# A change to a kernel

A Trainium2 kernel in raw Bass. Each change is traced through the code before it is run; then its result is given, and at the end why.

## The inputs

From the reference program:

~~~python
D_MODEL = 2048
BATCH = 1
SEQ = 256
DEPTH = 1
N_MEM = 256
NORM_EPS = 1e-6
NEG_INF = -1e30
A_HEADS = 12
A_KV_HEADS = 4
A_HEAD_DIM = 64
A_WIDTH = A_HEADS * A_HEAD_DIM
A_KV_WIDTH = A_KV_HEADS * A_HEAD_DIM
WINDOW = 128
BLOCK = 128
ROPE_THETA = 10000.0
R_HEADS = 12
R_HEAD_DIM = 64
R_WIDTH = R_HEADS * R_HEAD_DIM
DECAY_LORA = 64
ICLR_LORA = 64
N_DIR = 2
GN_EPS = 64e-5
R_SHIFT_WIDTH = 3 * R_WIDTH + N_DIR * DECAY_LORA + N_DIR * ICLR_LORA
X_HEADS = 4
X_HEAD_DIM = 128
X_WIDTH = X_HEADS * X_HEAD_DIM
N_BRANCH = 3
IN_WIDTH = (2 * A_WIDTH + 2 * A_KV_WIDTH + R_SHIFT_WIDTH + R_WIDTH
            + 2 * X_WIDTH + N_BRANCH * D_MODEL)
_first_inputs = first_inputs
_narrow_inputs = first_inputs
N_META = 16
POOL_WIDTH = D_MODEL
POOL_WINDOWS = (2, 4, 8, 16)
POOL_GROUPS = len(POOL_WINDOWS)
POOL_GROUP_DIM = POOL_WIDTH // POOL_GROUPS
LRU_WIDTH = D_MODEL
LRU_HEAD_DIM = 256
LRU_HEADS = LRU_WIDTH // LRU_HEAD_DIM
CONV_WIDTH = 4
LRU_C = 8.0
D_FF = 4 * D_MODEL
def setup_inputs(seed=0):
    out = dict(first_inputs(seed))
    for name, value in second_inputs(seed + 1).items():
        if name != "x":
            out[name + "_2"] = value
    for name, value in third_inputs(seed + 2).items():
        if name != "x":
            out[name + "_3"] = value
    return out
def setup_inputs(seed=0):
    import zlib
    import numpy as np
    out = dict(_drawn_inputs(seed))
    spreads = {}
    factors = {'meta_tokens_2': 8.0,
     'norm1_g_2': 8.0,
     'w_in_2': 3.139,
     'pool_w_2': 3.396,
     'pool_scale_2': 8.0,
     'conv_w_2': 64.0,
     'conv_b_2': 64.0,
     'gate_a_w_2': 64.0,
     'gate_a_b_2': 64.0,
     'gate_x_w_2': 64.0,
     'gate_x_b_2': 64.0,
     'lru_lambda_2': 64.0,
     'w_out_2': 3.13,
     'norm2_g_2': 64.0,
     'ln1_b_3': 2.698}
    for name, (base, spread) in spreads.items():
        noise = np.random.default_rng([zlib.crc32(name.encode()), seed]).standard_normal(out[name].shape)
        drawn = base * np.exp(spread * noise) if base else spread * noise
        out[name] = __import__('jax').numpy.asarray(drawn.astype(out[name].dtype))
    for name, factor in factors.items():
        out[name] = (out[name] * factor).astype(out[name].dtype)
    return out
~~~

## The kernel

This version passes the check below. Parts that the changes do not touch are left out, as marked.

~~~python
import numpy as np
import concourse.bass as bass
from concourse import mybir
from contextlib import ExitStack
P = 128
D = 2048
KT = D // P
T = 256
META = 16
TM = META + T
NB = T // P
HALF = KT // 2
# ... lines 13 to 15 left out
A_T = A_HEADS * HD // P
# ... lines 17 to 19 left out
CH = 64
NCH = T // CH
# ... lines 22 to 30 left out
FF_GROUPS = 4
# ... lines 32 to 50 left out
    N_TILES += _n
COUNT = dict(STREAM)
PAD = 0
N_UNITS = 2 * (N_TILES + PAD)
SHIFT_T = 3 * PAIRS + 2
ATTN_FIRST = 4
ATTN_BEFORE = 6
ATTN_UNITS = [[("silu", u if u < A_T else A_T + PAIRS + u - A_T), ("shift", ATTN_BEFORE + u)]
              + ([("shift", ATTN_BEFORE + A_T + X_T + u)] if ATTN_BEFORE + A_T + X_T + u < SHIFT_T else []) for u in range(A_T + X_T)]
ATTN_TILES = [("shift", k) for k in range(ATTN_BEFORE)] + [x for unit in ATTN_UNITS for x in unit]
BESIDE = 1 + 3
# ... lines 62 to 68 stand in the diff
RAW_BANK = (4, 5, 6, 7, 2, 3)
FOLDED, HALVED = ("gpool", "gelu", "conv3"), ("wout1", "wout2", "wout3")
PLAIN_BANKS, PLAIN_AHEAD = 6, 4
CENTRED = {5: (0, 1), 6: (2, 3), 7: (4, 5), 8: (6, 7), 9: (8,), 10: (9, 10), 11: (11,), 12: (12,), 13: (13,), 14: (14,)}
OWN = POOL_T
OWN_ORDER = [(0, j) for j in range(POOL_T)] + [
    x for g in range(1, 4) for x in [(g, 0), (g - 1, OWN), (g, 1), (g, 2), (g, 3)]] + [(3, OWN)]
PARAMS = [("mem_norm_g", 16), ("norm_g", 16), ("mu", 20), ("k_k", 6), ("k_a", 6), ("r_k", 6),
          ("w0", 12), ("a0", 12), ("ln_w", 6), ("ln_b", 6), ("gate_b", 48), ("q_g", 1), ("k_g", 1),
          ("xq_g", 1), ("xk_g", 1), ("sink", 24), ("norm1_g", 16), ("pool_scale", 16),
          ("conv_w2", 64), ("conv_b2", 16), ("gate_a_b", 16), ("gate_x_b", 16), ("lam", 16),
# ... lines 80 to 86 left out
CONSTS = [("ident", 128), ("ones", 128), ("bdones", 128), ("rot", 128), ("istack", 64),
# ... lines 88 to 95 left out
def constants():
    f = np.float32
    i = np.arange(P)
    head, s = i // CH, i % CH
# ... lines 100 to 114 left out
    incl = same & (s[:, None] <= s[None, :])
    c = np.arange(CH)[None, :]
    up, lo = s[:, None] < c, s[:, None] > c
    levels = [(s[:, None] >> (l + 1) == c >> (l + 1)) & (s[:, None] >> l != c >> l) for l in range(LEVELS)]
    t = np.arange(T)
    table = {
        "ident": np.eye(P), "ones": np.ones((P, P)), "bdones": same, "rot": rot,
        "istack": (s[:, None] == np.arange(CH)[None, :]), "cos": cos, "sin": sin,
        "amask": amask.reshape(P, NB * T), "incl_up": incl, "head_up": up, "head_lo": lo,
        "head_up_incl": s[:, None] <= c, "head_lo_incl": s[:, None] >= c, "first_up": up & levels[0],
        "first_lo": lo & levels[0], "levels": np.concatenate(levels, 1),
        "run_up": np.tile(t % CH != 0, (P, 1)), "run_lo": np.tile(t % CH != CH - 1, (P, 1)),
    }
    return np.ascontiguousarray(np.concatenate([table[n].astype(f) for n, _ in CONSTS], 1))
class Steps:
    def __init__(self, sem, names, before=0):
        self.sem, self.names, self.before = sem, list(names), before
        self.place = {n: k for k, n in enumerate(self.names)}
        assert len(self.place) == len(self.names), "a step's name stands twice"
        self.cursor = 0
    def at(self, name, it=None):
        n = self.before + self.place[name] + 1
        return n if it is None else it * len(self.names) + n
    def done(self, ins, name):
        assert self.names[self.cursor % len(self.names)] == name, (name, self.names[self.cursor % len(self.names)])
        self.cursor += 1
        ins.then_inc(self.sem, 1)
def need(eng, steps, name, it=None):
    eng.wait_ge(steps.sem, steps.at(name, it))
class Tile:
    def __init__(self, first, t, loops=()):
        self.first, self.t, self.loops = first, t, tuple(loops)
# ... lines 147 to 154 left out
    def later(self):
        return Tile(self.first, self.t + RING // 2, self.loops)
# ... lines 157 to 163 left out
    first = FIRST[phase] if first is None else first
# ... lines 165 to 174 left out
def build(nc, stream, consts, params, w2, a2, wgu, memT, xT, metaT, out):
# ... lines 176 to 179 left out
    with ctx:
# ... lines 181 to 186 left out
        def at(name, offset, shape, dtype=F):
            size = 4 * int(np.prod(shape[1:]))
            assert offset + size <= slab, (name, offset + size - slab)
            return nc.alloc_sbuf_tensor_at(name, list(shape), dtype, offset=base + offset)
# ... lines 191 to 211 left out
        def halves_added(v, phase, tile, ins, dst, bank, out_sem):
            ins.then_inc(half_out, 1)
# ... lines 214 to 221 left out
        def split_hi(act, tile, units=(0, 1)):
            if not tile.loops and tile.first + tile.t >= N_TILES + PAD:
                return
            for k in units:
                slot = (2 * tile.parity + k) % RING
                g = tile.first + tile.t
                act.wait_ge(raw_in[slot], tile.sum(16 * (g // 2 + 1), 8))
                if not tile.start:
                    act.wait_ge(units_used, tile.units(k + 1 - RING))
                nc.scalar.activation(w_hi[:, slot], raw[:, slot], ACT.Copy).then_inc(hi_ready, 1)
# ... lines 232 to 241 left out
        def product(dst, moving, slot, j, kt, first, last, n=T):
# ... lines 243 to 247 left out
        def both(moving, kt):
            if moving.shape[-1] == T:
                return moving[:, kt].rearrange("p a t -> p (a t)")
            return moving[:, kt, :, TM - T:]
        def wide_tile(pe, tile, moving, before=None):
# ... lines 253 to 299 left out
        class Norm:
# ... lines 301 to 307 left out
            def act_tile(self, act, kt):
                nc.scalar.activation(self.dst[:, kt, 0], self.src[:, kt], ACT.Identity, scale=col(self.g, kt)).then_inc(self.hi, 1)
# ... lines 310 to 315 left out
            def pool_tile(self, pool, kt):
                pool.wait_ge(self.sums, kt * 2 + 1)
                nc.gpsimd.tensor_tensor(self.sq[:], self.src[:, kt], self.src[:, kt], ALU.mult).then_inc(self.sums, 1)
# ... lines 319 to 326 left out
            def act_square(self, act, kt, squares, squared):
                nc.scalar.activation(squares[:, kt], self.src[:, kt], ACT.Square).then_inc(squared, 1)
# ... lines 329 to 401 left out
        def dve_scaled_phase(v, phase, norm, dst, out_sem, hooks=None, late=None, peel=1):
# ... lines 403 to 424 left out
        def act_func_phase(act, phase, tmp, pre_sem, dst, func, out_sem, hooks=None):
# ... lines 426 to 561 left out
        def dve_normed(v, first, last, name):
            need(v, at_v, f"rstd{last // 2 - 1}")
            for k, ((buf, c), g) in list(enumerate(zip(at_src, at_g)))[first:last]:
                ins = nc.vector.scalar_tensor_tensor(buf[:, c], buf[:, c], col(g, 0), rs_at[:, k], ALU.mult, ALU.mult)
            at_v.done(ins, name)
        def act_attn(act):
# ... lines 568 to 577 left out
            def exps(u):
# ... lines 579 to 581 left out
                for n in range(len(heads(u))):
                    src = sc[u % 2][:, n] if u < A_T else sc_bank(u, 0)[:, T * n:T * n + T]
# ... lines 584 to 697 left out
        def dve_attn(v):
            dve_beside(v, range(ATTN_FIRST))
            def soft(u):
                nb = len(heads(u))
                if u < A_T:
# ... lines 703 to 705 left out
                    mask = const("amask").rearrange("p (b k) -> p b k", b=NB)
# ... lines 707 to 711 left out
                    need(v, at_v, f"mask{u}")
# ... lines 713 to 772 left out
        v_tok = [at("v_tok0", B + 130 * K + 32, [P, NCH, CH]), at("v_tok1", 48 * K + 4 * N_CONST, [P, NCH, CH])]
        decay = [at(f"decay{d}", o, [P, NCH, CH + 1]) for d, o in enumerate((49 * K + 4 * N_CONST, B + 129 * K))]
        ends = [[at(f"ends{d}_{q}", B + 60 * K + 64 * (2 * d + q), [P, NCH, 1]) for q in range(2)] for d in range(2)]
        LASTING = ("abd", "rbd", "brt", "btok", "kv", "nkatv", "u")
        BEFORE = {"e3": "u", "th": "nkatv", "s": "kv", "ad": "btok", "bb": "brt", "kat": "kv", "krt": "nkatv"}
        FLAT = ("e3", "th", "s", "ad", "bb", "kd")
        pairs_of = []
        for d in range(2):
            o = B + 82 * K + 20 * K * d
            passing = {n: o + K * k for k, n in enumerate(("bbd", "kbd", "mt", "tm", "x", "kd"))}
            for q in range(2):
                place = dict(passing)
                place.update({n: o + K * ((13, 6)[q] + k) for k, n in enumerate(LASTING)})
                place.update({n: place[m] for n, m in BEFORE.items()})
# ... lines 787 to 792 stand in the diff
        def dirs_of(p):
            return [pairs_of[2 * d + p % 2] for d in range(2)]
        keep = [at("gate0", B + 122 * K, [P, PAIRS, T]), at("gate1", B + 48 * K, [P, PAIRS, T]), rkv[:, PAIRS:2 * PAIRS]]
        gate_kept = sem("gate_kept")
        nrm_kk = at("nrm_kk", B + 48 * K, [P, PAIRS, T])
        THIRDS = range(3)
        KK_UNITS = [A_T - 1 + b for b in THIRDS]
        kk_a = Steps(sem("kk_step_act"), ["sq0", "root0", "sq1", "sq2", "tanh", "root1", "root2"])
        kk_v = Steps(sem("kk_step_dve"), ["half", "max0", "inv0", "max1", "inv1", "kk0", "max2", "inv2", "kk1", "kk2"])
        kk_p = Steps(sem("kk_step_pe"), [f"stat{b}" for b in THIRDS])
        def third(ap, b):
            return ap[:, 2 * b:2 * b + 2]
# ... lines 805 to 825 left out
            kk_v.done(nc.vector.reciprocal(third(nrm_kk, b), third(nrm_kk, b)), f"inv{b}")
        def dve_kk_normed(v, b):
            need(v, kk_v, f"inv{b}")
            for p in (2 * b, 2 * b + 1):
                last = nc.vector.scalar_tensor_tensor(kkn[:, p], rkv[:, PAIRS + p], col("k_k", p), nrm_kk[:, p], ALU.mult, ALU.mult)
            kk_v.done(last, f"kk{b}")
        LV = range(1, LEVELS)
        ST = range(NCH)
        D2 = range(2)
        rw_o = Steps(sem("rwkv_pool"), [f"{n}{d}" for d in D2 for n in ("kbd", "rbd")]
                     + [f"{n}{d}" for d in D2 for n in (("t1_", "ml1_", "u0_", "u1_") if d == 0 else ("t1_", "ml1_"))]
# ... lines 837 to 843 stand in the diff
        rw_a = Steps(sem("rwkv_act"), [f"{n}{d}" for d in D2 for n in ("thw", "tha")] + ["vtok0", "vtok1"]
# ... lines 845 to 851 stand in the diff
        HOPS = [("SA", 0)] + [x for s in ST[1:] for x in (("S", s - 1), ("W", s), ("SA", s))] + [("S", NCH - 1)]
        def made(kinds):
            return [f"{n}{s}_{d}" for kind, s in HOPS for n, s, ds in kinds(kind, s) for d in ds]
        st_v = Steps(kk_v.sem, before=len(kk_v.names), names=made(lambda kind, s: {
            "S": [("S", s, D2)] if s < NCH - 1 else [("Y", "", D2)],
            "W": [("W", s, D2)] + ([("G", s, D2)] if s < NCH - 1 else []), "SA": []}[kind]))
        st_a = Steps(kk_a.sem, before=len(kk_a.names), names=made(lambda kind, s: [("SA", s, D2)] if kind == "SA" else []))
        st_p = Steps(kk_p.sem, before=len(kk_p.names), names=made(lambda kind, s: [(kind, s, D2)] if (kind, s) != HOPS[-1] else [("Y", "", (1, 0))]))
        def step_bank(p, d):
            return banks[d] if p < PAIRS - 1 else bank_of(d, 0)
        def out_bank(p, d):
            return banks[d] if p < PAIRS - 1 else bank_of(d, 1)
        tanh_warm = at("tanh_warm", 62 * K + 2016, [P, 1])
        warm_zero, warmed = sem("warm_zero"), sem("warmed")
        def bank_of(d, k):
            return banks[2 + 3 * d + k]
        def pair_tile(p, j):
            return Tile(FIRST["rwkv"], j, ((p, BESIDE),))
        def dve_pair_gate(v, p, j):
            tile = pair_tile(p, j)
# ... lines 872 to 874 left out
        def dve_pair_tile(v, p, j):
            dve_pair_gate(v, p, j)
            split_lo(v, pair_tile(p, j).later())
        def pe_pair_tiles(pe, p):
            taken = [0]
            def go(n):
                for k in range(taken[0], taken[0] + n):
                    tile, kt = pair_tile(p, k // KT), k % KT
                    if kt == 0:
                        if p > 0 or k >= 2 * KT:
                            pe.wait_ge(gate_kept, p * BESIDE + k // KT - 1)
                        elif k == KT:
                            pe.wait_ge(shift_copied, SHIFT_T)
                    if kt % HALF == 0:
                        pe.wait_ge(lo_ready, tile.units(kt // HALF + 1))
                    last = product(banks[tile.parity][:, 0:T], hx, (2 * tile.parity + kt // HALF) % RING, kt % HALF, kt, kt == 0, kt == KT - 1)
                    if kt % HALF == HALF - 1:
                        last.then_inc(units_used, 1)
                taken[0] += n
                assert taken[0] <= BESIDE * KT
            return go
        def chunks(ap):
            return ap.rearrange("p (c t) -> p c t", c=NCH)
        def four(ap):
            return ap.unsqueeze(1).broadcast_to([P, NCH, CH])
        def value_part(bank, k):
            return bank[:, T * k:T * k + T].rearrange("p (c i) -> p c i", c=NCH)
        def level(l):
            return four(const("levels")[:, CH * l:CH * l + CH])
        def halves():
            return [slice(CH * h, CH * h + CH) for h in range(2)]
        def chunk_of(d, s):
            return s if d == 0 else NCH - 1 - s
        def pool_rwkv(pool):
            need(pool, at_p, f"pv{A_T + X_T - 1}")
            pool.wait_ge(agate_out, A_T + X_T)
            for p in range(PAIRS):
                dirs = dirs_of(p)
                for d, w in enumerate(dirs):
                    need(pool, rw_v, f"kd{d}", p)
                    need(pool, rw_a, f"e3{d}", p)
                    rw_o.done(nc.gpsimd.tensor_tensor(w["kbd"][:], chunks(w["kd"][:]), chunks(w["e3"][:]), ALU.mult), f"kbd{d}")
                    rw_o.done(nc.gpsimd.tensor_tensor(w["rbd"][:], chunks(rkv[:, p]), w["e1"], ALU.mult), f"rbd{d}")
                ident = four(const("istack"))
                for d, w in enumerate(dirs):
                    need(pool, rw_v, f"m{d}", p)
                    rw_o.done(nc.gpsimd.tensor_tensor(w["tm"][:], w["tm"][:], ident, ALU.add), f"t1_{d}")
                    rw_o.done(nc.gpsimd.tensor_tensor(w["ml1"][:], w["mt"][:], level(1), ALU.mult), f"ml1_{d}")
                    if d == 0:
                        rw_o.done(nc.gpsimd.tensor_tensor(w["u"][:], w["mt"][:], level(0), ALU.mult), f"u0_{d}")
                        need(pool, rw_o, f"u0_{d}", p)
                        rw_o.done(nc.gpsimd.tensor_tensor(w["u"][:], w["u"][:], ident, ALU.add), f"u1_{d}")
                for l in LV[1:]:
                    for d, w in enumerate(dirs):
                        if l == 2:
                            need(pool, rw_a, f"ktok{d}", p)
                        elif l == 3:
                            need(pool, rw_p, f"kv{d}", p)
                        else:
                            need(pool, rw_p, f"X{l - 2}_{d}", p)
                        rw_o.done(nc.gpsimd.tensor_tensor(w[f"ml{l}"][:], w["mt"][:], level(l), ALU.mult), f"ml{l}_{d}")
                    if l == 2:
                        u = dirs[1]["u"]
                        need(pool, rw_v, "u0_1", p)
                        rw_o.done(nc.gpsimd.tensor_tensor(u[:], u[:], ident, ALU.add), "u1_1")
        def act_rwkv(act):
            need(act, kk_v, "half")
            act.wait_ge(shift_step, 3 * SHIFT_T)
            def hop(p, n):
                kind, s = HOPS[n]
                if p >= 0 and kind == "SA":
                    for d, w in enumerate(dirs_of(p)):
                        need(act, st_p, f"SA{s}_{d}", p)
                        st_a.done(nc.scalar.activation(w["nkatv"][:, chunk_of(d, s)], step_bank(p, d)[:, 0:CH], ACT.Copy), f"SA{s}_{d}")
            def pair(p, between):
                dirs, last = dirs_of(p), p == PAIRS - 1
                nc.scalar.activation(tanh_warm[:], tanh_warm[:], ACT.Tanh).then_inc(warmed, 1)
                for d, w in enumerate(dirs):
                    need(act, rw_p, f"zw{d}", p)
                    rw_a.done(nc.scalar.activation(w["th"][:], bank_of(d, 0)[:, 0:T], ACT.Tanh, scale=0.5,
                                                   bias=hw_sb[:, bass.ds(p + PAIRS * d, 1)]), f"thw{d}")
                    need(act, rw_p, f"za{d}", p)
                    rw_a.done(nc.scalar.activation(w["ad"][:], bank_of(d, 1)[:, 0:T], ACT.Tanh, scale=0.5,
                                                   bias=hw_sb[:, bass.ds(p + (2 + d) * PAIRS, 1)]), f"tha{d}")
                need(act, rw_p, "vtok0", p)
                rw_a.done(nc.scalar.activation(v_tok[0][:], value_part(bank_of(0, 2), 0), ACT.Copy), "vtok0")
                need(act, rw_p, "vtok1", p)
                rw_a.done(nc.scalar.activation(v_tok[1][:], value_part(bank_of(1, 2), 0), ACT.Copy), "vtok1")
                split_hi(act, pair_tile(p, 0).later(), (0,))
                for d, w in enumerate(dirs):
                    need(act, rw_v, f"s{d}", p)
                    rw_a.done(nc.scalar.activation(w["e1"], chunks(w["s"][:]), ACT.Exp, scale=-HALF_DECAY), f"e1{d}")
                    rw_a.done(nc.scalar.activation(w["e3"][:], w["s"][:], ACT.Exp, scale=HALF_DECAY), f"e3{d}")
                split_hi(act, pair_tile(p, 0).later(), (1,))
                split_hi(act, pair_tile(p, 1).later(), (0,))
                if not last:
# ... lines 971 to 978 stand in the diff
                for d, w in enumerate(dirs):
                    rw_a.done(nc.scalar.activation(w["ends"][:], w["end"], ACT.Copy), f"end{d}")
# ... lines 981 to 987 stand in the diff
                        need(act, rw_p, f"X{l}_{d}", p)
                        if l > 1:
                            need(act, rw_p, f"U{l - 1}_{d}", p)
                        rw_a.done(nc.scalar.activation(w["x"][:], value_part(bank_of(d, 1), 0), ACT.Copy), f"X{l}_{d}")
                        hop(p - 1, 2 * (l - 1) + d)
                    between(f"level{l}")
                if not last:
                    split_hi(act, pair_tile(p, 3).later(), (1,))
            for p in range(PAIRS - 1):
                pair(p, lambda place: None)
            p = PAIRS - 1
            pair(p, lambda place: act_gn_early(act, place))
            for n, (kind, s) in enumerate(HOPS):
                hop(p, n)
                if kind == "SA":
                    act_gn_early(act, f"step{s}")
                    if s == 1:
                        split_hi(act, pair_tile(p, 2).later(), (1,))
            split_hi(act, pair_tile(p, 3).later())
            need(act, st_p, "Y_1", p)
            need(act, st_v, "Y_1", p)
        def dve_rwkv(v):
            need(v, kk_v, "kk2")
            for d in D2:
                nc.vector.memset(decay[d][:, :, CH * d:CH * d + 1], 1.0).then_inc(warm_zero, 1)
            v.wait_ge(warm_zero, 3)
            def hop(p, n):
# ... lines 1015 to 1017 left out
                if kind == "S" and s < NCH - 1:
                    for d, w in enumerate(dirs):
                        c = chunk_of(d, s)
                        need(v, rw_a, f"end{d}", p)
# ... lines 1022 to 1024 left out
                        st_v.done(nc.vector.scalar_tensor_tensor(w["kv"][:, c], step_bank(p, d)[:, 0:CH], w["ends"][:, c], w["kv"][:, c],
                                                                 ALU.mult, ALU.add), f"S{s}_{d}")
                if kind == "W":
                    for d, w in enumerate(dirs):
                        c = chunk_of(d, s)
                        need(v, st_p, f"W{s}_{d}", p)
                        st_v.done(nc.vector.tensor_tensor(w["nkatv"][:, c], w["nkatv"][:, c], step_bank(p, d)[:, 0:CH], ALU.subtract), f"W{s}_{d}")
# ... lines 1032 to 1036 left out
                if kind == "S" and s == NCH - 1:
                    for d in D2:
# ... lines 1039 to 1041 left out
                        st_v.done(nc.vector.tensor_tensor(yall[:, p], yall[:, p], value_part(out_bank(p, d), 0), ALU.add), f"Y_{d}")
            def pair(p, between):
                dirs, ending = dirs_of(p), p == PAIRS - 1
                if p > 0:
                    split_lo(v, pair_tile(p - 1, 3).later())
                for d, w in enumerate(dirs):
                    run = const("run_up" if d == 0 else "run_lo")
                    turn = (lambda ap: ap) if d == 0 else (lambda ap: ap[:, ::-1])
                    need(v, rw_a, f"thw{d}", p)
                    rw_v.done(nc.vector.tensor_scalar(w["th"][:], w["th"][:], 1.0, None, ALU.add), f"u{d}")
                    need(v, rw_v, f"u{d}", p)
                    rw_v.done(nc.vector.tensor_tensor_scan(turn(w["s"][:]), turn(run), turn(w["th"][:]), 0.0, ALU.mult, ALU.add), f"s{d}")
                split_lo(v, pair_tile(p, 0).later(), (0,))
                for d, w in enumerate(dirs):
                    need(v, rw_a, f"tha{d}", p)
                    rw_v.done(nc.vector.tensor_scalar(w["ad"][:], w["ad"][:], 0.5, 0.5, ALU.mult, ALU.add), f"ad{d}")
                    need(v, rw_v, f"ad{d}", p)
                    rw_v.done(nc.vector.tensor_tensor(w["bb"][:], kkn[:, p], w["ad"][:], ALU.mult), f"bb{d}")
                    rw_v.done(nc.vector.tensor_scalar(w["kd"][:], w["ad"][:], 1.0, col("k_a", p), ALU.subtract, ALU.mult), f"t{d}")
                    need(v, rw_v, f"t{d}", p)
                    rw_v.done(nc.vector.scalar_tensor_tensor(w["kd"][:], w["kd"][:], 1.0, rkv[:, PAIRS + p], ALU.add, ALU.mult), f"kd{d}")
                dve_pair_gate(v, p, 0)
                for d, w in enumerate(dirs):
                    need(v, rw_a, f"e3{d}", p)
                    rw_v.done(nc.vector.tensor_tensor(w["abd"][:], chunks(kkn[:, p]), w["e2"], ALU.mult), f"abd{d}")
                    rw_v.done(nc.vector.tensor_tensor(w["bbd"][:], chunks(w["bb"][:]), chunks(w["e3"][:]), ALU.mult), f"bbd{d}")
                split_lo(v, pair_tile(p, 0).later(), (1,))
                ks = dirs[0]["kd"]
                need(v, rw_o, "rbd1", p)
                rw_v.done(nc.vector.tensor_tensor(ks[:], ks[:], dirs[1]["kd"][:], ALU.add), "ks")
                need(v, rw_v, "ks", p)
                rw_v.done(nc.vector.tensor_scalar(ks[:], ks[:], col("r_k", p), None, ALU.mult), "ksr")
                need(v, rw_v, "ksr", p)
                rw_v.done(nc.vector.tensor_tensor(rkv[:, p], rkv[:, p], ks[:], ALU.mult), "q")
                split_lo(v, pair_tile(p, 1).later(), (0,))
                if not ending:
                    dve_pair_gate(v, p, 1)
# ... lines 1079 to 1094 stand in the diff
                    dve_pair_gate(v, p, 2)
                    split_lo(v, pair_tile(p, 2).later(), (0,))
                for d, w in enumerate(dirs):
                    need(v, rw_p, f"krtv{d}", p)
                    rw_v.done(nc.vector.tensor_scalar(w["nkatv"][:], value_part(bank_of(d, 0), 0), -1.0, None, ALU.mult), f"nkatv{d}")
                    part = value_part(bank_of(d, 0), 1)
                    if d == 0:
                        last = nc.vector.tensor_scalar(yall[:, p], part, 1.0, None, ALU.mult)
                    else:
                        need(v, rw_v, "krtv0", p)
                        last = nc.vector.tensor_tensor(yall[:, p], yall[:, p], part, ALU.add)
                    rw_v.done(last, f"krtv{d}")
                need(v, rw_p, "u0_1", p)
                rw_v.done(nc.vector.scalar_tensor_tensor(dirs[1]["u"][:], value_part(bank_of(1, 2), 0), -1.0, four(const("first_lo")),
                                                         ALU.mult, ALU.mult), "u0_1")
                split_lo(v, pair_tile(p, 2).later(), (0,) if ending else (1,))
                dve_pair_gate(v, p, 2 if ending else 3)
                for d, w in enumerate(dirs):
                    need(v, rw_p, f"kv{d}", p)
                    rw_v.done(nc.vector.tensor_tensor(w["kv"][:], value_part(bank_of(d, 0), 0), w["end"].broadcast_to([P, NCH, CH]), ALU.mult), f"kv{d}")
                def grow(name, l, d, dst, k):
                    need(v, rw_p, f"{name}{l}_{d}", p)
                    rw_v.done(nc.vector.tensor_tensor(dirs[d][dst][:], dirs[d][dst][:], value_part(bank_of(d, k), 0), ALU.add), f"{name}{l}_{d}")
                for l in LV:
                    if l > 1:
                        grow("T", l - 1, 1, "tm", 0)
# ... lines 1121 to 1123 left out
                    if l < LEVELS - 1:
                        grow("T", l, 0, "tm", 0)
# ... lines 1126 to 1130 left out
            for p in range(PAIRS - 1):
                pair(p, lambda place: None)
            p = PAIRS - 1
            pair(p, lambda place: dve_gn_early(v, place))
            for n, (kind, s) in enumerate(HOPS):
                hop(p, n)
                if kind == "SA":
                    dve_gn_early(v, f"step{s}")
                    if s == 2:
                        split_lo(v, pair_tile(p, 2).later(), (1,))
        def pe_rwkv(pe):
            pe.wait_ge(agate_pre, A_T + X_T)
            pe.wait_ge(in_lora, 48)
            for p in range(PAIRS):
                go = pe_pair_tiles(pe, p)
                def heads2(out, lhs, rhs, start=True, stop=True, cross=0):
                    for r in D2:
                        last = nc.tensor.matmul(out[halves()[r ^ cross]], lhs[halves()[r]], rhs[halves()[r]], start=start, stop=stop)
                    return last
                def each(bank, lhs, rhs, o=0):
                    for c in range(NCH):
                        last = heads2(bank[:, o + CH * c:o + CH * c + CH], lhs[:, c], rhs[:, c])
                    return last
                def both(*products):
                    for c in range(NCH):
                        for bank, o, lhs, rhs, cross, name in products:
                            last = heads2(bank[:, o + CH * c:o + CH * c + CH], lhs[:, c], rhs if rhs is istack else rhs[:, c], cross=cross)
                            if c == NCH - 1:
                                rw_p.done(last, name)
                istack = const("istack")
                dirs, last_pair = dirs_of(p), p == PAIRS - 1
                w0, w1 = dirs
                gram = GO_GRAM_LAST if last_pair else GO_GRAM
                if p == 0:
                    go(GO_START)
                pe.wait_ge(rw_v.sem, p * len(rw_v.names))
                need(pe, kk_a, "tanh")
                need(pe, at_v, f"y{A_T + X_T - 2}")
                for d in D2:
                    h = halves()[d]
                    rw_p.done(nc.tensor.matmul(bank_of(d, 0)[:, 0:T], w2_sb[h, p], rkv[h, 18], start=True, stop=True), f"zw{d}")
                    rw_p.done(nc.tensor.matmul(bank_of(d, 1)[:, 0:T], a2_sb[h, p], rkv[h, 19], start=True, stop=True), f"za{d}")
                need(pe, at_v, f"y{A_T + X_T - 1}")
                v_pair = chunks(rkv[:, 2 * PAIRS + p])
                both((bank_of(0, 2), 0, v_pair, istack, 0, "vtok0"), (bank_of(1, 2), 0, v_pair, istack, 1, "vtok1"))
                if p > 1:
                    need(pe, st_v, "Y_1", p - 2)
# ... lines 1178 to 1201 stand in the diff
                both(*[(bank_of(d, 0), T, w["krt"], v_tok[d], d, f"krtv{d}") for d, w in enumerate(dirs)])
# ... lines 1203 to 1209 stand in the diff
                both(*[(bank_of(d, 0), 0, w["ktok"], v_tok[d], d, f"kv{d}") for d, w in enumerate(dirs)])
                def level_x(l, d):
                    w = dirs[d]
                    need(pe, rw_o, f"ml{l}_{d}", p)
                    if l == 1:
                        need(pe, rw_o, f"t1_{d}", p)
                        need(pe, rw_a, f"ktok{d}", p)
                    else:
                        need(pe, rw_v, f"T{l - 1}_{d}", p)
                    return bank_of(d, 1), 0, w[f"ml{l}"], w["tm"], d, f"X{l}_{d}"
                def level_known(l, d):
                    need(pe, rw_a, f"X{l}_{d}", p)
                    if l == 1:
                        need(pe, rw_o, f"u1_{d}", p)
                        need(pe, rw_a, f"btok{d}", p)
                        need(pe, rw_v, f"kv{d}", p)
                    else:
                        need(pe, rw_v, f"U{l - 1}_{d}", p)
                def level_t(l, d):
                    level_known(l, d)
                    return bank_of(d, 0), 0, dirs[d]["u"], dirs[d]["x"], d, f"T{l}_{d}"
                def level_u(l, d):
                    level_known(l, d)
                    return bank_of(d, 2), 0, dirs[d]["x"], dirs[d]["u"], 0, f"U{l}_{d}"
                def hop(p, n):
# ... lines 1235 to 1237 left out
                    if kind == "W":
                        for d, w in enumerate(dirs):
                            need(pe, st_v, f"S{s - 1}_{d}", p)
                            st_p.done(heads2(step_bank(p, d)[:, 0:CH], w["abd"][:, chunk_of(d, s)], w["kv"][:, chunk_of(d, s - 1)]), f"W{s}_{d}")
                    if kind == "SA":
                        if s == 0 and p < PAIRS - 1:
                            pe.wait_ge(gate_kept, (p + 2) * BESIDE - (1 if p + 1 == PAIRS - 1 else 0))
                        for d in D2:
                            if s > 0:
                                need(pe, st_v, f"W{s}_{d}", p)
                            else:
                                need(pe, rw_v, f"U{LEVELS - 1}_{d}", p)
                        for d, w in enumerate(dirs):
                            c = chunk_of(d, s)
                            st_p.done(heads2(step_bank(p, d)[:, 0:CH], w["u"][:, c], w["nkatv"][:, c], cross=d), f"SA{s}_{d}")
                    if kind == "S":
                        for d in D2:
                            need(pe, st_a, f"SA{s}_{d}", p)
                        if s < NCH - 1:
                            for d, w in enumerate(dirs):
                                c = chunk_of(d, s)
                                st_p.done(heads2(step_bank(p, d)[:, 0:CH], w["btok"][:, c], w["nkatv"][:, c], cross=d), f"S{s}_{d}")
                        else:
                            (a, b), (y0, y1) = dirs, (value_part(out_bank(p, d), 0) for d in D2)
                            for c in range(NCH):
                                last0 = heads2(y0[:, c], a["brt"][:, c], a["nkatv"][:, c], stop=False)
                                last1 = heads2(y1[:, c], b["brt"][:, c], b["nkatv"][:, c], cross=1)
                                if c > 0:
                                    last0 = heads2(y0[:, c], a["rbd"][:, c], a["kv"][:, c - 1], start=False, stop=c == NCH - 1)
                                if c < NCH - 1:
                                    last0 = heads2(y0[:, c], b["rbd"][:, c], b["kv"][:, c + 1], start=False)
                            st_p.done(last1, "Y_1")
                            st_p.done(last0, "Y_0")
                for l in LV:
                    if l == 1:
                        both(level_x(l, 0))
                    else:
                        both(level_x(l, 0), level_t(l - 1, 1))
                        both(level_u(l - 1, 1))
                    hop(p - 1, 2 * (l - 1))
                    if l < LEVELS - 1:
                        both(level_t(l, 0), level_x(l, 1))
                    else:
                        both(level_x(l, 1))
                    both(level_u(l, 0))
# ... lines 1283 to 1293 left out
        Y_PIECES = [(2, 0, 4, 2), (0, 3, 14, 1), (0, 5, 0, 2), (0, 4, 2, 1), (0, 7, 3, 1), (1, 4, 12, 2), (0, 2, 15, 1), (1, 0, 6, 4), (0, 0, 10, 2)]
# ... lines 1295 to 1332 left out
        def dve_gn_early(v, place):
# ... lines 1334 to 1339 left out
            if place in CENTER_AT:
                k = CENTER_AT[place]
                need(v, gn_v, "mean")
                part = y24[:, two_pairs(k)]
                gn_v.done(nc.vector.tensor_tensor(part, part, wide(gmean[:, two_pairs(k)]), ALU.subtract), f"center{k}")
            if place == "step1":
                need(v, gn_a, "sq")
                for k in range(2):
                    part = two_pairs(k)
# ... lines 1349 to 1351 left out
            if place == f"step{NCH - 1}":
# ... lines 1353 to 1355 left out
                for k in range(2):
                    part = y24[:, two_pairs(k)]
# ... lines 1358 to 1371 left out
        def act_gn_hi(act, q):
            part, o, kt, n = Y_PIECES[q]
# ... lines 1374 to 1421 left out
        def dve_gn_lo(v, q):
            part, o, kt, n = Y_PIECES[q]
# ... lines 1424 to 1436 left out
                        last = nc.tensor.matmul(out[h], y24[h, 8 * b + n], const("istack")[h], start=True, stop=True)
# ... lines 1438 to 1450 left out
        def act_merge(act):
            def body(tile):
# ... lines 1453 to 1465 left out
                else:
                    act.wait_ge(mg_step, rnd(tile, 5, 5))
                    nc.scalar.activation(mg[:, m, 0], mt_[:, 0], ACT.Copy).then_inc(mg_hi, 1)
                    split_hi(act, tile.later())
            run_tiles(act, "merge_a", 4, body)
        def dve_merged(v, tile, m, bank, gates, count):
            v.wait_ge(gate_out, count(3, 3))
            for b in range(N_BRANCH):
                ins = nc.vector.tensor_tensor(mt_[:, b], banks[bank + b][:, 0:T], gates[:, b], ALU.mult)
                ins.then_inc(mg_step, 1)
# ... lines 1476 to 1506 left out
        def branches(pe, tile, bank, before=None):
            for k in range(2):
                pe.wait_ge(lo_ready, tile.units(k + 1))
                for j in range(HALF):
                    kt = HALF * k + j
                    n, (a, z) = next((n, s) for n, s in enumerate(SPANS) if s[0] <= kt < s[1])
                    q, part, o = next((q, part, o + kt - c) for q, (part, o, c, m) in enumerate(Y_PIECES) if c <= kt < c + m)
# ... lines 1514 to 1540 left out
        def act_merge_b(act):
            def body(tile):
# ... lines 1543 to 1547 left out
                nc.scalar.activation(mg[:, tile.local(1, MERGE_A), 0], mt_[:, 0], ACT.Copy).then_inc(mg_hi, 1)
# ... lines 1549 to 1608 left out
        def act_pool(act, tiles):
            for tile, g, j, n in own_tiles("pool")[tiles]:
                split_hi(act, tile.later(), (0,))
                if j != OWN:
                    act.wait_ge(vp_step, 3 * n + 3)
                    nc.scalar.activation(dhl[:, n % 5, 0], dt[n % 2][:], ACT.Copy).then_inc(d_hi, 1)
# ... lines 1615 to 1723 left out
        def act_lru(act, tiles):
            for tile, g, j, n in own_tiles("lru")[tiles]:
                if j != OWN:
                    split_hi(act, tile.later())
                    act.wait_ge(conv_step, 4 * n + 4)
                    nc.scalar.activation(xchl[:, n % 5, 0], xc[:, xc_slot(n)], ACT.Copy).then_inc(xc_hi, 1)
# ... lines 1730 to 1750 left out
        def dve_lru(v, tiles):
            for tile, g, j, n in own_tiles("lru")[tiles]:
# ... lines 1753 to 1761 left out
                for k in range(CONV2):
                    tap = row[:, LP - k:LP - k + TM]
                    w = col("conv_w2", n + KT * (CONV2 - 1 - k))
                    if k == 0:
                        ins = nc.vector.tensor_scalar(xa[:], tap, w, col("conv_b2", n), ALU.mult, ALU.add)
                    else:
# ... lines 1768 to 1771 left out
                        ins = nc.vector.scalar_tensor_tensor(dst, tap, w, xa[:], ALU.mult, ALU.add)
                    ins.then_inc(conv_step, 1)
# ... lines 1774 to 1852 left out
        def act_glru(act):
            def body(tile):
# ... lines 1855 to 1861 left out
                nc.scalar.activation(mg2[:, tile.local(), 0], mt2[b][:], ACT.Copy).then_inc(mg2_hi, 1)
# ... lines 1863 to 1904 left out
        def dve_add_phase(v, phase, dst, scale, out_sem, norm=None, before=None, after=None, peel=1):
            def body(tile):
                tile_done(v, tile)
                m = tile.local()
                ins = nc.vector.scalar_tensor_tensor(dst[:, m], dst[:, m], scale, banks[tile.parity][:, 0:T], ALU.mult, ALU.add)
                if phase in HALVED:
                    halves_added(v, phase, tile, ins, dst[:, m], banks[tile.parity], out_sem)
                else:
                    ins.then_inc(out_sem, 1)
# ... lines 1914 to 1919 left out
        class Mlp:
# ... lines 1921 to 1948 left out
            def place(self, tile, g):
# ... lines 1950 to 1963 left out
            def act_hidden(self, act, tile, g):
# ... lines 1965 to 1970 left out
                nc.scalar.activation(self.hid[:, m, 0], self.q[b][:], ACT.Copy).then_inc(self.hi, 1)
# ... lines 1972 to 1976 left out
            def act(self, act, hooks=None, last=None, ahead=None):
                def up(tile, g):
# ... lines 1979 to 1998 left out
            def dve(self, v, hooks=None, last=None, ahead=None):
                def up(tile, g):
# ... lines 2001 to 2011 left out
                    if self.norm is None:
                        ins = nc.vector.tensor_scalar(self.r[b][:], self.s[b][:], 0.0, None, ALU.max)
                    else:
                        ins = nc.vector.scalar_tensor_tensor(self.r[b][:], self.s[b][:], 0.0, self.norm.rstd[:],
                                                             ALU.max, ALU.mult)
                    ins.then_inc(self.relu, 1)
# ... lines 2018 to 2039 left out
            def pe(self, pe, before, after=None, entry=None, last=None):
                def up(tile, g):
# ... lines 2042 to 2088 left out
        def dve_conv3(v):
            nc.vector.memset(hp[:], 0.0).then_inc(hp_zero, 1)
            v.wait_ge(hp_zero, 1)
            def body(tile):
# ... lines 2093 to 2108 left out
                elif kind == 1:
# ... lines 2110 to 2112 left out
                    for k in range(CONV3):
                        tap, w = hp[:, 2 - k:2 - k + T], col("conv_w3", nth(C3_T * (CONV3 - 1 - k)))
                        if k == 0:
                            ins = nc.vector.tensor_scalar(ca[:], tap, w, None, ALU.mult)
                        else:
                            v.wait_ge(c3_step, nth(k, 4))
                            ins = nc.vector.scalar_tensor_tensor(ca[:], tap, w, ca[:], ALU.mult, ALU.add)
                        ins.then_inc(c3_step, 1)
# ... lines 2121 to 2253 left out
        def dve_gla(v):
# ... lines 2255 to 2290 left out
            def scores():
                need(v, g_o, "zero")
                mask = const("incl_up").bitcast(mybir.dt.uint32).unsqueeze(1).broadcast_to([P, 4, P])
# ... lines 2294 to 2296 left out
            def states(h):
# ... lines 2298 to 2301 left out
                for c in range(NCH - 1):
                    new = banks[DL_BANK[c]][:, 0:T]
                    if c == 0:
                        ins = nc.vector.tensor_copy(row[:, c], new)
                    else:
                        need(v, g_v, f"st{h}_{c - 1}")
                        ins = nc.vector.scalar_tensor_tensor(row[:, c], row[:, c - 1], dcy[:, NCH * h + c:NCH * h + c + 1],
# ... lines 2309 to 2425 left out
        class LayerNorm:
# ... lines 2427 to 2444 left out
            def part(self, q):
# ... lines 2446 to 2548 left out
        def act_gb(act):
            for n in range(2):
                nc.scalar.activation(xraw[:, :, T + n], gb_part(n), ACT.Copy).then_inc(raw_hi, 1)
# ... lines 2552 to 2555 left out
        def act_raw(act, kts):
            for kt in kts:
                act.wait_ge(ln1.centred, kt + 1)
                nc.scalar.activation(xraw[:, kt, 0:T], ln1.d[:, kt], ACT.Copy, scale=col("ln1_g", kt)).then_inc(raw_hi, 1)
# ... lines 2560 to 2848 left out
def stream_of(a):
# ... lines 2850 to 2869 left out
    def with_own(w, own):
        four = np.concatenate([full_tiles(w).reshape(4, 4, 2, P, HALF, P), own], 1)
# ... lines 2872 to 2875 left out
    def mlp(w1, w2):
        up = full_tiles(w1).reshape(FF_GROUPS, KT, 2, P, HALF, P)
# ... lines 2878 to 2925 left out
~~~

## The check

Each version is built for the chip and then run in the instruction-level simulator with its race detector on. The run must end, and the outputs must be finite and agree with the reference within bounds. A version can fail by a data race, a semaphore race, a deadlock, NaN or inf, wrong values, a read of memory that it has not written, or a refusal by the build. The simulator fills memory that was never written with NaN and refuses most reads of bytes that still belong to an earlier tile.

## Change 1, to the kernel above

~~~diff
--- before.py
+++ after.py
@@ -62,7 +62,7 @@
 MERGE_A = 10
 GO_START = 2
 GO_ALONE = (2, 2, 1, 2, 1, 2, 2, 1, 2, 1)
-GO_GRAM, GO_GRAM_LAST = (11, 10, 10), (5, 4, 8)
+GO_GRAM, GO_GRAM_LAST = (14, 14), (9, 8)
 SHIFT_OF = 2
 SHIFT_TILE = 3
 RAW = 6
@@ -787,6 +787,7 @@
                 place.update({"ktok": place["bbd"], "ml1": place["x"], "ml2": place["kbd"], "ml3": place["bbd"],
                               "ml4": place["kbd"], "ml5": place["bbd"]})
                 w = {n: at(f"{n}_{d}{q}", a, [P, T] if n in FLAT else [P, NCH, CH]) for n, a in place.items()}
+                w["ar"] = at(f"ar_{d}{q}", place["abd"], [P, 2, NCH, CH])
                 w["e1"], w["e2"] = decay[d][:, :, 1 - d:CH + 1 - d], decay[d][:, :, d:CH + d]
                 w["end"], w["ends"] = decay[d][:, :, CH * (1 - d):CH * (1 - d) + 1], ends[d][q]
                 pairs_of.append(w)
@@ -837,7 +838,7 @@
                      + [f"ml2_{d}" for d in D2] + ["u1_1"] + [f"ml{l}_{d}" for l in LV if l > 2 for d in D2])
         rw_v = Steps(sem("rwkv_dve"), [f"{n}{d}" for d in D2 for n in ("u", "s")] + [f"{n}{d}" for d in D2 for n in ("ad", "bb", "t", "kd")]
                      + [f"{n}{d}" for d in D2 for n in ("abd", "bbd")] + ["ks", "ksr", "q"]
-                     + [f"{n}{d}" for n in ("mt", "kat", "m", "brt", "krt") for d in D2]
+                     + [f"{n}{d}" for n in ("mt", "m", "kat", "brt", "krt") for d in D2]
                      + [f"{n}{d}" for d in D2 for n in ("nkatv", "krtv")] + ["u0_1", "kv0", "kv1"]
                      + [n for l in LV for n in ([f"T{l - 1}_1", f"U{l - 1}_1"] if l > 1 else [])
                         + ([f"T{l}_0"] if l < LEVELS - 1 else []) + [f"U{l}_0"]] + [f"U{LEVELS - 1}_1"])
@@ -845,7 +846,7 @@
                      + [f"{n}{d}" for d in D2 for n in ("e1", "e3")] + [f"btok{d}" for d in D2] + [f"ktok{d}" for d in D2]
                      + [f"end{d}" for d in D2] + [f"X{l}_{d}" for l in LV for d in D2])
         rw_p = Steps(sem("rwkv_pe"), [f"{n}{d}" for d in D2 for n in ("zw", "za")] + ["vtok0", "vtok1"]
-                     + [f"{n}{d}" for n in ("mt", "kat", "m", "brt", "krt", "btok") for d in D2]
+                     + [f"{n}{d}" for n in ("gb", "gk", "m", "btok") for d in D2]
                      + [f"{n}{d}" for n in ("katv", "krtv") for d in D2] + ["u0_1", "ktok0", "ktok1", "kv0", "kv1"]
                      + [n for l in LV for n in [f"X{l}_0"] + ([f"T{l - 1}_1", f"U{l - 1}_1"] if l > 1 else [])
                         + ([f"T{l}_0"] if l < LEVELS - 1 else []) + [f"X{l}_1", f"U{l}_0"]] + [f"U{LEVELS - 1}_1"])
@@ -971,8 +972,12 @@
                     split_hi(act, pair_tile(p, 1).later(), (1,))
                 for d, w in enumerate(dirs):
                     need(act, rw_p, f"btok{d}", p)
-                    rw_a.done(nc.scalar.activation(w["btok"][:], value_part(bank_of(d, 2), 0), ACT.Copy), f"btok{d}")
-                split_hi(act, pair_tile(p, 1 if last else 2).later(), (1,) if last else (0,))
+                    need(act, rw_v, f"m{d}", p)
+                    rw_a.done(nc.scalar.activation(w["btok"][:], value_part(bank_of(d, 2), 1), ACT.Copy), f"btok{d}")
+                if last:
+                    split_hi(act, pair_tile(p, 1).later(), (1,))
+                else:
+                    split_hi(act, pair_tile(p, 2).later())
                 for d, w in enumerate(dirs):
                     need(act, rw_p, f"ktok{d}", p)
                     rw_a.done(nc.scalar.activation(w["ktok"][:], value_part(bank_of(d, 1), 0), ACT.Copy), f"ktok{d}")
@@ -981,7 +986,6 @@
                 if last:
                     split_hi(act, pair_tile(p, 2).later(), (0,))
                 else:
-                    split_hi(act, pair_tile(p, 2).later(), (1,))
                     split_hi(act, pair_tile(p, 3).later(), (0,))
                 for l in LV:
                     for d, w in enumerate(dirs):
@@ -1079,16 +1083,19 @@
                     split_lo(v, pair_tile(p, 1).later(), (1,))
                 up, first, incl = ([const(n) for n in names] for names in (("head_up", "head_lo"), ("first_lo", "first_up"),
                                                                            ("head_up_incl", "head_lo_incl")))
-                for n, k, dst, mask, sign in (("mt", 0, "mt", up, -1.0), ("kat", 1, "kat", up, 1.0), ("m", 2, "tm", first, -1.0)):
+                for n, of, k, part, dst, mask, sign in (("mt", "gb", 0, 0, "mt", up, -1.0), ("m", "btok", 2, 0, "tm", first, -1.0),
+                                                        ("kat", "gk", 1, 0, "kat", up, 1.0), ("brt", "gb", 0, 1, "brt", incl, None),
+                                                        ("krt", "gk", 1, 1, "krt", incl, None)):
                     for d, w in enumerate(dirs):
-                        need(v, rw_p, f"{n}{d}", p)
-                        rw_v.done(nc.vector.scalar_tensor_tensor(w[dst][:], value_part(bank_of(d, k), 0), sign, four(mask[d]), ALU.mult, ALU.mult), f"{n}{d}")
+                        need(v, rw_p, f"{of}{d}", p)
+                        src = value_part(bank_of(d, k), part)
+                        if sign is None:
+                            ins = nc.vector.tensor_tensor(w[dst][:], src, four(mask[d]), ALU.mult)
+                        else:
+                            ins = nc.vector.scalar_tensor_tensor(w[dst][:], src, sign, four(mask[d]), ALU.mult, ALU.mult)
+                        rw_v.done(ins, f"{n}{d}")
                 if ending:
                     dve_pair_gate(v, p, 1)
-                for k, n in enumerate(("brt", "krt")):
-                    for d, w in enumerate(dirs):
-                        need(v, rw_p, f"{n}{d}", p)
-                        rw_v.done(nc.vector.tensor_tensor(w[n][:], value_part(bank_of(d, k), 0), four(incl[d]), ALU.mult), f"{n}{d}")
                 if ending:
                     split_lo(v, pair_tile(p, 1).later(), (1,))
                 else:
@@ -1178,24 +1185,19 @@
                 go(BESIDE * KT - sum(gram) - (sum(GO_ALONE) if last_pair else 0) - (GO_START if p == 0 else 0))
                 for d in D2:
                     need(pe, rw_v, f"bbd{d}", p)
-                both(*[(bank_of(d, 0), 0, w["bbd"], w["abd"], d, f"mt{d}") for d, w in enumerate(dirs)])
-                for d in D2:
-                    need(pe, rw_o, f"kbd{d}", p)
-                both(*[(bank_of(d, 1), 0, w["kbd"], w["abd"], d, f"kat{d}") for d, w in enumerate(dirs)])
+                    need(pe, rw_o, f"rbd{d}", p)
+                for k, n in enumerate(("bbd", "kbd")):
+                    for c in range(NCH):
+                        for d, w in enumerate(dirs):
+                            out = bank_of(d, k)[:].rearrange("p (a c i) -> p a c i", a=2, c=NCH)
+                            for r in D2:
+                                last = nc.tensor.matmul(out[halves()[r ^ d], :, c], w[n][halves()[r], c], w["ar"][halves()[r], :, c], start=True, stop=True)
+                            if c == NCH - 1:
+                                rw_p.done(last, f"g{n[0]}{d}")
                 need(pe, rw_a, "vtok1", p)
                 both(*[(bank_of(d, 2), 0, w["abd"], w["bbd"], d, f"m{d}") for d, w in enumerate(dirs)])
+                both(*[(bank_of(d, 2), T, w["bbd"], istack, d, f"btok{d}") for d, w in enumerate(dirs)])
                 go(gram[0])
-                for d in D2:
-                    need(pe, rw_v, f"mt{d}", p)
-                    need(pe, rw_o, f"rbd{d}", p)
-                both(*[(bank_of(d, 0), 0, w["bbd"], w["rbd"], d, f"brt{d}") for d, w in enumerate(dirs)])
-                for d in D2:
-                    need(pe, rw_v, f"kat{d}", p)
-                both(*[(bank_of(d, 1), 0, w["kbd"], w["rbd"], d, f"krt{d}") for d, w in enumerate(dirs)])
-                for d in D2:
-                    need(pe, rw_v, f"m{d}", p)
-                both(*[(bank_of(d, 2), 0, w["bbd"], istack, d, f"btok{d}") for d, w in enumerate(dirs)])
-                go(gram[1])
                 for d in D2:
                     need(pe, rw_v, f"krt{d}", p)
                 both(*[(bank_of(d, 0), 0, w["kat"], v_tok[d], d, f"katv{d}") for d, w in enumerate(dirs)])
@@ -1203,7 +1205,7 @@
                 need(pe, rw_a, "btok1", p)
                 both((bank_of(1, 2), 0, w1["bbd"], w1["abd"], 0, "u0_1"))
                 both(*[(bank_of(d, 1), 0, w["kbd"], istack, d, f"ktok{d}") for d, w in enumerate(dirs)])
-                go(gram[2])
+                go(gram[1])
                 for d in D2:
                     need(pe, rw_a, f"ktok{d}", p)
                     need(pe, rw_v, f"krtv{d}", p)
~~~

### Trace

1. The diff, hunk by hunk.
- `GO_GRAM`, `GO_GRAM_LAST` shrink to two entries: the `go()` counts, banks 0 and 1, `gate_kept`, `lo_ready`.
- New alias `w["ar"]`, shape `[P, 2, NCH, CH]`, at `place["abd"]`.
- `rw_v` names: mt, m, kat, brt, krt.
- `rw_p` names: gb, gk, m, btok.
- ACT `btok` reads part 1 of `bank_of(d, 2)` and waits on DVE `m{d}`. Both units of `split_hi(pair_tile(p, 2).later())` move ahead of `ktok`.
- The later `(1,)` split is removed.
- DVE: one loop of five evacuations over both parts of banks k = 0, 1 and part 0 of k = 2, all ahead of `dve_pair_gate(v, p, 1)` when ending.
- PE: fused matmuls with `ar` moving. `btok` goes to column T of bank k = 2. Four wait groups go.
- The last `go` uses `gram[1]`.

2. Does `ar` cover abd then rbd? `LASTING` begins `("abd", "rbd")`, placed K apart. A `[P, 4, 64]` fp32 tile is 1024 bytes. The line defining K is left out. The layout of 6 passing and 2 × 7 lasting tiles in `20 * K` gives one tile per K, so `ar[:, 0]` is abd and `ar[:, 1]` is rbd. The end is `place["abd"]` + 2K, inside the same 20K, so there is no growth.

3. Who writes those bytes before the read? DVE writes `w["abd"]` and Pool writes `w["rbd"]`, every p, under their own names. Nothing writes under `ar`. Does the check count these bytes as another tile's? The stated rule refuses bytes that still belong to an earlier tile. These are fixed-address tensors in raw Bass, and the bytes hold the data wanted. The printed aliases differ in kind: `ktok` over `bbd` and `th` over `nkatv` are written under their own name first. How the simulator books a read through a third name is not printed. This stays an open risk, not a finding.

4. Ordering of the fused reads. `need(pe, rw_v, f"bbd{d}", p)`: `abd{d}` completes on the same counter one step earlier. `need(pe, rw_o, f"rbd{d}", p)`: `rw_o` runs kbd0, rbd0, kbd1, rbd1, so for p = 0 the waits are 2 and 4. Count 4 includes every increment of kbd0 and kbd1, so the dropped `kbd{d}` wait is implied.

5. Shapes and values. The bank viewed as `[128, 2, 4, 64]` gives `out[half, :, c]` of shape `[64, 2, 64]`, columns 64c and 256 + 64c. The moving operand is `[64, 2, 64]`, N = 128, with an outer step of 256 elements inside a 512-element row. The stationary operand is `[64, 64]`. For c = 3 the last column is 256 + 192 + 63 = 511, inside one bank. Part 0 is n·abd (mt, kat) and part 1 is n·rbd (brt, krt), with cross `r ^ d` as before. Each matmul has `start=True, stop=True`. The Trainium skill, PSUM — Partial Sum Buffer, says the first flag clears bits over the bank and quadrants but not data, so other chunks survive. The row tile r = 0 writes quadrants of half d and r = 1 the other half, so the two never share a bank and quadrant. Names `g{n[0]}{d}` come out gb0, gb1, gk0, gk1, matching the list.

6. Are banks k = 0, 1 free for the fused writes? ACT read them at `thw`, `tha`. DVE `bbd{d}` follows `need(v, rw_a, f"e3{d}")`, and e3 counts after thw and tha. Part 1 was last read by the previous pair's `krtv` in bank k = 0 and `krt` in bank k = 1, covered by `pe.wait_ge(rw_v.sem, p * len(rw_v.names))`. Closed.

7. Bank k = 2. PE writes `m0, m1` into part 0 and `btok0, btok1` into part 1. DVE `m{d}` waits on `btok{d}`, the last write to that bank: in `both`, c = 3, d = 0 ends bank 4, and the following matmuls hit bank 7. ACT waits on PE `btok{d}` and DVE `m{d}`, so the two readers do not overlap. The next PE write, `u0_1` into bank 7, waits `rw_a "btok1"`, which implies DVE m1. Bank 4 is next written at `U1_0` after `need(pe, rw_a, f"btok{d}")`. The earlier ACT `vtok` reads are closed by `need(pe, rw_a, "vtok1", p)`.

8. Removed waits: DVE `mt{d}`, `kat{d}`, `m{d}` before overwrites. Those overwrites are gone. `katv` and `krtv` write both parts of k = 0 after `need(pe, rw_v, f"krt{d}")`. The new order is mt0, mt1, m0, m1, kat0, kat1, brt0, brt1, krt0, krt1, so krt1 counts last and covers all reads of k = 0 and k = 1, including those before `ktok` overwrites k = 1. `ktok` SBUF aliases `bbd`. ACT writes it after PE `ktok{d}`, which follows every PE read of bbd in matmul order; the Trainium skill, TensorE: Matmul & The Clock Gate, states that matmuls start and end in program order.

9. DVE destinations. `brt` lies over `bb`, read by DVE `bbd{d}`; the wait on `gb{d}` follows that step through PE. `kat` lies over `s` (`kv`), read by ACT e1 and e3, covered through bbd. `krt` lies over `th`, last read by the scan. Pool waits `m{d}` and then reads `mt` and `tm`; mt1 precedes m0 in the count. Closed.

10. Counts and deadlock, non-last pairs, 64 products.
- p = 0: 2 + 34 = 36, then 14 → 50, then 14 → 64. Old: 33 for the first stage, 44, 54, 64.
- p = 1 to 4: 36, 50, 64.

The first stage reaches k = 32..35: `gate_kept >= 4p + 1` and unit 0 of tile 2. Old k = 32 at p = 0 needed both too. For p ≥ 1, the gate of tile 0 comes before `abd` on DVE, and needs only k ≤ 15. The split feeding tile 2 unit 0 is `pair_tile(p, 0).later(), (0,)`, early on both engines.

`go(14)` to 50 needs tile 2 unit 1, tile 3 unit 0 and `gate_kept >= 4p + 2`. All three are issued on DVE before the evacuation loop and wait on k ≤ 31 only.

ACT's moved unit-1 split of tile 2's successor waits for `units_used` of k = 40..47. With RING = 4, as the slot arithmetic suggests, these fall in `go(gram[0])`. That call precedes any PE wait on `ktok{d}`, and ACT `btok1` is issued before the split. The old middle `go` ended at 54, so the margin narrows to 50, still past 48. `go` to 64 needs tile 3 unit 1, from the split before the loop. No cycle.

11. Last pair, p = 5. `GO_ALONE` sums to 16 and 9 + 8 = 17 equals 5 + 4 + 8. The stages are 31, 40, 48; old 31, 36, 40, 48.
- `go(9)` finishes tile 1 at k = 31 and needs the gate of tile 0 and unit 0 of tile 2, both early.
- DVE `dve_pair_gate(v, p, 1)` now follows krt, and needs k = 31, done in `go(9)` without DVE.
- ACT's split `(1,)` of tile 1's successor also needs k = 31.
- `go(8)` needs tile 2 unit 1, early as well.

The total still reaches 64.

12. Weighing. The step names match their lists, the banks are guarded per reader, the products equal the old ones, and the `go` counts close without a cycle. No fault is certain on the printed lines. The riskiest new access is the PE read through `w["ar"]`, bytes written as abd and rbd. Its order is closed by `need(pe, rw_v, f"bbd{d}", p)` and `need(pe, rw_o, f"rbd{d}", p)`; the bookkeeping of the alias in step 3 is the remaining possibility of a refused read. The shared bank k = 2 is closed by `need(act, rw_v, f"m{d}", p)`. The forecast is a pass.

Verdict before the run: it passes the check (chance of passing: 66 in 100).

### Result

The version read memory that it had not written, or went out of bounds.

~~~text
RuntimeError: Attempt to read data for sbuf tensor ar_00_135 (id: 93) accessed memory that's potentially conflicting with
  - abd_00_115 (line 190, 
~~~

## Trying a fix

Step 3 of the trace names this fault: a read under `ar` of bytes written as abd. The message's `ar_00_135` (id 93) is direction 0, parity 0, conflicting with `abd_00_115`; line 190 is `at`'s allocation, and the message is cut there. One tensor must own both tiles.

~~~diff
--- before.py
+++ after.py
@@ -787,6 +787,7 @@
                 place.update({"ktok": place["bbd"], "ml1": place["x"], "ml2": place["kbd"], "ml3": place["bbd"],
                               "ml4": place["kbd"], "ml5": place["bbd"]})
-                w = {n: at(f"{n}_{d}{q}", a, [P, T] if n in FLAT else [P, NCH, CH]) for n, a in place.items()}
+                w = {n: at(f"{n}_{d}{q}", a, [P, T] if n in FLAT else [P, NCH, CH]) for n, a in place.items() if n not in ("abd", "rbd")}
                 w["ar"] = at(f"ar_{d}{q}", place["abd"], [P, 2, NCH, CH])
+                w["abd"], w["rbd"] = w["ar"][:, 0], w["ar"][:, 1]
                 w["e1"], w["e2"] = decay[d][:, :, 1 - d:CH + 1 - d], decay[d][:, :, d:CH + d]
                 w["end"], w["ends"] = decay[d][:, :, CH * (1 - d):CH * (1 - d) + 1], ends[d][q]
~~~

DVE's `abd` and Pool's `rbd` now write halves of the tensor that the fused matmul reads, so every access has one owner, at the same addresses and with no more space. Shapes stay `[P, NCH, CH]`, and views take the same slices as `v_pair`. The waits on `bbd` and `rbd` already order the reads. The risk is a left-out line that needs a whole tensor, or a later fault in the banks or counts that the early stop hid. Chance of passing: 86 in 100.

The patched version passed the check.

The run confirms that one tensor for both tiles ends the refusal; the patched version was not run on a chip. The patch only quiets the check: instructions, operand bytes and waits stay as they were, and nothing is given up. "at the same addresses" rests, for `rbd`, on K being 1024 bytes, likely but on a left-out line.

## Why change 1 failed

The deciding rule is the simulator's, shown by the message: most reads through one tensor of bytes last written under another's name are refused, whatever their value, this one among them. The change gave the fused operand a name that no line writes. Before it, each product read `w["abd"]` or `w["rbd"]` under the name it was written by. By the code only the checker objects: the waits on `bbd{d}` and `rbd{d}` order this read. The chip was not run.

The trace in hindsight. Step 3 held the cause and let it go. It wrote "Nothing writes under `ar`" and noted that the other aliases are written under their own name first, then closed with "This stays an open risk, not a finding." The printed `at(f"ar_{d}{q}", ...)` makes a new tensor with one reader and no writer, so the refusal comes on every schedule. Step 12 did name this access the riskiest, but it wrote "No fault is certain on the printed lines" and forecast a pass; ordering waits do not close an ownership question. Step 1 also says that both units of `split_hi(pair_tile(p, 2).later())` move ahead of `ktok`; the diff shows that unit 0 stood there already and only unit 1 moved, which does not bear on the failure.

Step 10's "33 for the first stage" is 2 + 31 = 33 products, k up to 32, and stands; its "still past 48" rests on RING = 4, which the step inferred from the slot arithmetic and which is not printed. The trace named no second fault; the patched version keeps the waits, banks and `go` counts of steps 4 to 11, and it passed.

To carry over. When a change allocates a new fixed-address tensor over existing ones to read them as one operand, list its writers by name. If there are none, the simulator refuses most reads of it even when the bytes are right and ordered. For those reads the bytes have to be written through the new tensor first, for example with the old names made views of it.
